# A change to a kernel

A Trainium2 kernel in raw Bass. Each change is traced through the code before it is run; then its result is given, and at the end why.

## The inputs

From the reference program:

~~~python
D_MODEL = 1024
BATCH = 1
SEQ = 1024
DEPTH = 1
CHUNK = 64
POOL_WIDTH = 512
POOL_WINDOWS = (2, 4, 8, 16)
POOL_GROUPS = len(POOL_WINDOWS)
POOL_GROUP_DIM = POOL_WIDTH // POOL_GROUPS
HEAD_DIM = 64
N_Q_HEADS = 8
N_KV_HEADS = 2
GQA_GROUP = N_Q_HEADS // N_KV_HEADS
WINDOW = 128
WINDOW_CHUNKS = WINDOW // CHUNK
ROPE_THETA = 500000.0
ROT_DIM = HEAD_DIM // 4
Q_WIDTH = N_Q_HEADS * HEAD_DIM
KV_WIDTH = N_KV_HEADS * HEAD_DIM
IN_WIDTH = POOL_WIDTH + Q_WIDTH + 2 * KV_WIDTH + 2 * D_MODEL
SPLITS = (POOL_WIDTH,
          POOL_WIDTH + Q_WIDTH,
          POOL_WIDTH + Q_WIDTH + KV_WIDTH,
          POOL_WIDTH + Q_WIDTH + 2 * KV_WIDTH,
          POOL_WIDTH + Q_WIDTH + 2 * KV_WIDTH + D_MODEL)
PEER_HEADS = 8
PEER_QDIM = 256
PEER_HALF = PEER_QDIM // 2
N_KEYS = 128
N_EXPERTS = N_KEYS * N_KEYS
PEER_TOPK = 16
PEER_BLOCK = 128
EPS = 1e-6
kernel_name = "chunk_causal_pool_swa_peer_hybrid"
_drawn_inputs = setup_inputs
def setup_inputs(seed: int = 0) -> dict:
    key = jax.random.key(seed)
    ks = jax.random.split(key, 17)
    f32 = jnp.float32
    n = lambda k, shape: jax.random.normal(k, shape, f32)
    return {
        "x": n(ks[0], (BATCH, SEQ, D_MODEL)),
        "g_mix": 1.0 + 0.02 * n(ks[1], (DEPTH, D_MODEL)),
        "w_in": n(ks[2], (DEPTH, D_MODEL, IN_WIDTH)) * D_MODEL ** -0.5,
        "w_pool_grp": n(ks[3], (DEPTH, POOL_GROUPS, POOL_GROUP_DIM, POOL_GROUP_DIM)) * POOL_GROUP_DIM ** -0.5,
        "pool_scale": 1.0 + 0.02 * n(ks[4], (DEPTH, POOL_WIDTH)),
        "attn_sinks": 0.5 * n(ks[5], (DEPTH, N_Q_HEADS)),
        "w_branch_pool": n(ks[6], (DEPTH, POOL_WIDTH, D_MODEL)) * POOL_WIDTH ** -0.5,
        "w_branch_attn": n(ks[7], (DEPTH, Q_WIDTH, D_MODEL)) * Q_WIDTH ** -0.5,
        "w_out": n(ks[8], (DEPTH, D_MODEL, D_MODEL)) * D_MODEL ** -0.5,
        "g_ffn": 1.0 + 0.02 * n(ks[9], (DEPTH, D_MODEL)),
        "w_peer_q": n(ks[10], (DEPTH, D_MODEL, PEER_HEADS * PEER_QDIM)) * D_MODEL ** -0.5,
        "peer_keys_1": n(ks[11], (DEPTH, N_KEYS, PEER_HALF)) * PEER_HALF ** -0.5,
        "peer_keys_2": n(ks[12], (DEPTH, N_KEYS, PEER_HALF)) * PEER_HALF ** -0.5,
        "expert_down": n(ks[13], (DEPTH, N_EXPERTS, D_MODEL)) * D_MODEL ** -0.5,
        "expert_up": n(ks[14], (DEPTH, N_EXPERTS, D_MODEL)) * PEER_HEADS ** -0.5,
        "g_final": 1.0 + 0.02 * n(ks[15], (D_MODEL,)),
    }
def setup_inputs(seed=0):
    import zlib
    import numpy as np
    out = dict(_drawn_inputs(seed))
    spreads = {}
    factors = {'g_mix': 2.83, 'pool_scale': 9.47, 'attn_sinks': 64.0, 'g_final': 23.536, 'g_ffn': 22.391}
    for name, (base, spread) in spreads.items():
        noise = np.random.default_rng([zlib.crc32(name.encode()), seed]).standard_normal(out[name].shape)
        drawn = base * np.exp(spread * noise) if base else spread * noise
        out[name] = __import__('jax').numpy.asarray(drawn.astype(out[name].dtype))
    for name, factor in factors.items():
        out[name] = (out[name] * factor).astype(out[name].dtype)
    return out
~~~

## The kernel

This version passes the check below. Parts that the changes do not touch are left out, as marked.

~~~python
from contextlib import ExitStack
import concourse.bass as bass
from concourse import mybir
import numpy as np
P = 128
D = 1024
KD = D // P
T = 1024
TG = 512
NG = T // TG
TT = TG // P
NBLK = T // P
# ... lines 13 to 16 left out
HD = 64
CH = 64
WK = CH + P
PH = 8
NK = 128
NPAIR = NK // 2
TOPK = 16
NSEL = PH * TOPK
EPS = 1e-6
DB = 3
ND = NBLK - DB
DT = ND * P
LEAD = (TT - DB) * P
DENSE = [*range(TT, NBLK), *range(DB, TT)]
SPLIT = ((0, 2), (2, ND))
# ... lines 32 to 35 left out
RING = 3
# ... lines 37 to 47 left out
NTILE = len(TILES)
TILE = {tile: i for i, tile in enumerate(TILES)}
# ... lines 50 to 54 left out
V_GMIX, V_GFFN, V_PSCALE = 0, KD, 2 * KD
# ... lines 56 to 59 left out
PRE = list(range(4, NPAIR, 10))
# ... lines 61 to 103 left out
    before = sum(len(ROOTS[norm]) for norm in NORMS[:NORMS.index((g, n))])
# ... lines 105 to 111 left out
def mixer(nc, io, scr):
    with ExitStack() as ctx:
# ... lines 114 to 125 left out
        def sem(name):
            return ctx.enter_context(nc.semaphore(name))
# ... lines 128 to 169 left out
        cols = place("cols", [P, 3, DT], F32, at_cols)
# ... lines 171 to 212 left out
        w_high, w_low = sem("m_w_high"), sem("m_w_low")
# ... lines 214 to 321 left out
        def _(sp):
# ... lines 323 to 325 left out
            def load_tile(n):
# ... lines 327 to 329 left out
                src = io["tiles"][i] if g < NG else io["downT"][2 * PRE[i // 2] + i % 2]
# ... lines 331 to 384 left out
        def _(pe):
            pe.sem_inc(job_full, NJ)
            pe.wait_ge(consts_in, 16 * 2)
            for g in range(NG):
# ... lines 389 to 394 left out
                def weights(*tile):
                    n = g * NTILE + TILE[tile]
                    pe.wait_ge(w_low, n + 1)
                    return whi[:, n % RING], wlo[:, n % RING]
# ... lines 399 to 402 left out
                def project(job, tile, half=None):
                    out = by_tile(begin(*job)[:])
                    w_hi, w_lo = weights(*tile)
# ... lines 406 to 507 left out
                def out_term(k, t, n):
                    out = begin("xo", t, n) if k == 0 else bank("xo", t, n)
                    ts, ds = slice(t * P, (t + 1) * P), slice(n * 512, (n + 1) * 512)
                    w_hi, w_lo = (w[:, (g * NTILE + TILE["out", k]) % RING] for w in (whi, wlo))
# ... lines 512 to 569 left out
            for n in range(3 * ND):
# ... lines 571 to 574 left out
                src = (sel_all[:, 0], gate_all[:], sel_all[:, 1])[n // ND][:, n % ND]
# ... lines 576 to 579 left out
        def _(act):
# ... lines 581 to 591 left out
            def root(g, n, of):
                act.wait_ge(var_ready, roots_until(g, n, of[0]))
                at = slice(of[0], of[-1] + 1)
                nc.scalar.activation(std[:, at], var[:, at], ACT.Sqrt).then_inc(std_ready, 1)
            def scaled(g, n, t):
                act.wait_ge(rinv_ready, roots_until(g, n, t))
                ds = part_scaled("act", g, n, t)
                nc.scalar.activation(scaled_place(g, n, t)[:, ds], x[:, t, ds], ACT.Copy,
                                     scale=rinv[:, t:t + 1]).then_inc(h_by["act"], 1)
# ... lines 601 to 634 left out
            for g in range(NG):
# ... lines 636 to 656 left out
                def expon(t):
# ... lines 658 to 666 left out
                    for hd in range(NH):
                        src = bank("sc", t, hd // 2)[:, hd % 2 * WK:(hd % 2 + 1) * WK]
                        nc.scalar.activation(pr_of(t, hd // 4)[:, hd % 4, CH:], src, ACT.Exp, bias=negm[:, hd:hd + 1], scale=HD ** -0.5,
                                             accum_out=rs[t % 2][:, hd:hd + 1]).then_inc(exp_ready, 1)
# ... lines 671 to 678 left out
                for t in range(TT):
                    wait_job(act, g, "grp", t)
                    nc.scalar.activation(ypT[:, t], bank("grp", t)[:], ACT.Copy,
                                         scale=vecs[:, V_PSCALE + t:V_PSCALE + t + 1]).then_inc(yp_ready, 1)
# ... lines 683 to 696 left out
                for m in range(KD):
                    for i, n in enumerate(("gp", "ga")):
                        src = sg[:, m, i] if m < 2 else bank(n, m)[:]
# ... lines 700 to 734 left out
                more = g + 1 < NG
# ... lines 736 to 774 left out
        def _(pool):
            own, made = [0], [0]
            def link(ins):
                own[0] += 1
                ins.then_inc(pool_own, 1)
                pool.wait_ge(pool_own, own[0])
            def tile_low(to):
                while made[0] < min(to, LAST):
                    n = made[0]
                    pool.wait_ge(w_high, n + 1)
                    nc.gpsimd.tensor_tensor(wlo[:, n % RING], raw[:, n % RING], whi[:, n % RING].bitcast(F32),
                                            ALU.subtract).then_inc(w_low, 1)
                    made[0] += 1
            def pool_mean(g, j):
                pool.wait_ge(p_ready, g * NPOOL + j + 1)
                src, lo = pT[:, j], 0
                for i in range(j + 1):
                    lo += 1 << i
                    dst = sums[:, i % 2]
                    link(nc.gpsimd.tensor_tensor(dst[:, lo:], src[:, lo:], src[:, lo - (1 << i):PAD + TG - (1 << i)], ALU.add))
                    src = dst
# ... lines 796 to 798 left out
                nc.gpsimd.tensor_tensor(pooled[:, j], src[:, PAD:], pT[:, j, PAD:], ALU.subtract).then_inc(pooled_ready, 1)
                pool.wait_ge(pooled_ready, g * NPOOL + j + 1)
            def choose(g, hd, i):
                cols = slice(hd * TOPK, (hd + 1) * TOPK)
# ... lines 803 to 809 left out
                for n in (8, 4, 2, 1):
                    dst = hit[:, :, :, 0:n] if n > 1 else sel[:, i, :, cols].unsqueeze(3)
# ... lines 812 to 820 left out
                nc.gpsimd.tensor_copy(eidx[:, :, cols], scaled).then_inc(chosen, 1)
                pool.wait_ge(chosen, g * PH + hd + 1)
            def keep_choice(g):
                pool.wait_ge(topk_done, g + 1)
                of = slice(g * TT, (g + 1) * TT)
                for name, src in (("sel1", sel[:, 0]), ("sel2", sel[:, 1]), ("eidx", eidx[:]), ("gate", gate[:])):
                    if name != "eidx" or g + 1 < NG:
                        pool.dma_start(scr[name][of].rearrange("t p n -> p t n"), src).then_inc(choice_out, 16)
# ... lines 829 to 834 left out
            nc.gpsimd.tensor_scalar(h[:, 1], x[:, 1], rinv[:, 1:2], None, ALU.mult).then_inc(h_by["pool"], 1)
            for g in range(NG):
# ... lines 837 to 872 left out
                if g + 1 == NG:
                    for hd in range(PH):
                        choose(g, hd, 0)
                        tile_low(made[0] + 1)
                        if hd == 2:
                            pool.wait_ge(lead_high, 1)
                            nc.gpsimd.tensor_tensor(*(v.rearrange("p (k n) -> p k n", k=KD) for v in (hlo[:, TT], x[:, 0])),
                                                    hT[:, :, TT].bitcast(F32), ALU.subtract).then_inc(lead_low, 1)
# ... lines 881 to 892 left out
        def _(dve):
            own = [0]
            def link(ins):
                own[0] += 1
                ins.then_inc(dve_own, 1)
                dve.wait_ge(dve_own, own[0])
# ... lines 899 to 903 left out
            def norm_start(g, n, of):
                dve.wait_ge(ssq_ready, roots_until(g, n, of[0]))
                at = slice(of[0], of[-1] + 1)
                nc.vector.tensor_scalar(var[:, at], ssq[:, at], 1.0 / D, EPS, ALU.mult, ALU.add).then_inc(var_ready, 1)
            def norm_end(g, n, of):
# ... lines 909 to 914 left out
                nc.vector.tensor_tensor(rinv[:, at], rinv[:, at], tmp[:, at], ALU.mult).then_inc(rinv_ready, 1)
            def scaled(g, n, t):
                dve.wait_ge(rinv_ready, roots_until(g, n, t))
                ds = part_scaled("dve", g, n, t)
                nc.vector.tensor_scalar(h[:, t, ds], x[:, t, ds], rinv[:, t:t + 1], None, ALU.mult).then_inc(h_by["dve"], 1)
            def turned_low(g, n, k):
# ... lines 921 to 925 left out
                nc.vector.scalar_tensor_tensor(out=hlo[:, 0:TT, k * P:(k + 1) * P], in0=by_tile(bank(*job)[:]), scalar=gain,
                                               in1=hT[:, k, 0:TT].bitcast(F32), op0=ALU.mult, op1=ALU.subtract).then_inc(hT_low, 1)
            def top16(chains):
                def step(op, first):
                    for c, (scores, masked, values, places) in enumerate(chains):
                        if not first:
                            dve.wait_ge(dve_own, done[c])
                        mark(op(scores, masked, values, places))
                        done[c] = own[0]
                done = [0] * len(chains)
# ... lines 936 to 946 left out
            def top_pairs(g, hd, values, places, to, ahead=()):
                cols = slice(hd * TOPK, (hd + 1) * TOPK)
# ... lines 949 to 966 left out
                row, low, is_last = cijf[:, 0], cijf[:, 1], spot[:, 1]
# ... lines 968 to 985 left out
            def last_choice(i):
# ... lines 987 to 989 left out
                nc.vector.tensor_reduce(sel[:, i, :, (PH - 1) * TOPK:], hit, AX.X, ALU.add).then_inc(last_chosen, 1)
            def gates_start():
                by_head = gate[:].rearrange("p t (h k) -> p t h k", h=PH)
                link(nc.vector.tensor_copy(gsm[:], by_head[:, :, :, 0]))
                nc.vector.tensor_tensor(by_head, by_head, gsm[:].unsqueeze(3).to_broadcast([P, TT, PH, TOPK]),
                                        ALU.subtract).then_inc(garg_ready, 1)
            def gates_end(g):
# ... lines 997 to 1000 left out
                nc.vector.tensor_tensor(by_head, by_head, gsm[:].unsqueeze(3).to_broadcast([P, TT, PH, TOPK]),
                                        ALU.mult).then_inc(topk_done, 1)
# ... lines 1003 to 1012 left out
            for g in range(NG):
                more = g + 1 < NG
# ... lines 1015 to 1019 left out
                for i in range(5):
# ... lines 1021 to 1025 left out
                    nc.vector.tensor_tensor(to, rot[:, 0], rot[:, 1], ALU.add).then_inc(roped, 1)
                    dve.wait_ge(roped, g * 5 + i + 1)
                sink = vecs[:, V_SINK:V_SINK + NH]
                def maxima(t):
# ... lines 1030 to 1039 left out
                    nc.vector.tensor_tensor(sarg, sink, mx, ALU.subtract).then_inc(m_ready, 1)
                    dve.wait_ge(m_ready, g * TT + t + 1)
                def ya_low(t):
                    dve.wait_ge(yaT_ready, g * TT + t + 1)
                    ts = slice(t * P, (t + 1) * P)
                    nc.vector.tensor_tensor(yalo[:, :, ts], bank("pv", t)[:].rearrange("p (j c) -> p j c", j=4),
                                            yaT[:, :, ts].bitcast(F32), ALU.subtract).then_inc(yaT_low, 1)
                def shares(t):
                    for kv in range(2):
# ... lines 1049 to 1053 left out
                        nc.vector.tensor_tensor(part, part, den[:, of].unsqueeze(2).to_broadcast([P, 4, WK]),
                                                ALU.mult).then_inc(pr_ready, 1)
# ... lines 1056 to 1059 left out
                for t in range(TT):
# ... lines 1061 to 1067 left out
                    nc.vector.scalar_tensor_tensor(out=yplo[:, t], in0=bank("grp", t)[:],
                                                   scalar=vecs[:, V_PSCALE + t:V_PSCALE + t + 1],
                                                   in1=ypT[:, t].bitcast(F32), op0=ALU.mult, op1=ALU.subtract).then_inc(yp_low, 1)
# ... lines 1071 to 1073 left out
                for m in range(KD):
# ... lines 1075 to 1079 left out
                    nc.vector.tensor_tensor(sg[:, m % 2, 0], sg[:, m % 2, 0], sg[:, m % 2, 1], ALU.add).then_inc(merged, 1)
                    dve.wait_ge(m_high, g * KD + m + 1)
                    nc.vector.tensor_tensor(mlo[:, m], sg[:, m % 2, 0], mhi(m).bitcast(F32), ALU.subtract).then_inc(m_low, 1)
# ... lines 1083 to 1097 left out
                for t in range(TT):
                    if t:
                        finish_norm(t - 1)
                    for n in range(2):
                        wait_job(dve, g, "xo", t, n)
                        part = x[:, t, n * 512:(n + 1) * 512]
                        nc.vector.tensor_tensor(part, part, bank("xo", t, n)[:], ALU.add).then_inc(x2_ready, 1)
# ... lines 1105 to 1108 left out
                if g == 0:
# ... lines 1110 to 1113 left out
                    for b in range(DB):
                        nc.vector.scalar_tensor_tensor(out=x[:, b], in0=x[:, b], scalar=rinv[:, b:b + 1], in1=gffn[:],
                                                       op0=ALU.mult, op1=ALU.mult).then_inc(h2_ready, 1)
# ... lines 1117 to 1119 left out
                for hd in range(PH):
                    if more and hd == 2:
                        norm_start(g + 1, 0, range(TT))
                    if more and hd == 3:
                        dve.wait_ge(h2_ready, DB)
# ... lines 1125 to 1136 left out
TC = 64
NTC = DT // TC
QUADS = TC // 4
SOON = 8
SPLIT_AHEAD = 16
def gate_table(nc, io, scr, kept, late):
    ROH = 4
    NQUAD = NTC * QUADS
    const, cols = kept["const"], kept["cols"]
    chunk_out, first_out = late["chunk_out"], late["first_out"]
    with ExitStack() as ctx:
        def sem(name):
            return ctx.enter_context(nc.semaphore(name))
        hot = nc.alloc_sbuf_tensor_at("hot", [P, ROH, 2, 4, P], F32, offset=kept["at_hot"])
        assert kept["at_hot"] + ROH * 2 * 4 * P * 4 <= late["split_at"]
        out = nc.alloc_sbuf_tensor_at("t_out", [P, 2, NPAIR, 2, TC], F32, offset=late["out_at"])
# ... lines 1153 to 1159 left out
        def _(sp):
            late["first_loads"](sp)
            for c in range(NTC):
                sp.wait_ge(quad_kept, QUADS * (c + 1))
                dst = scr["table"][:, :, c].rearrange("q p n -> p q n")
                src = out[:, c % 2].rearrange("p q e t -> p q (e t)")
                if c == NTC - 1:
                    sp.dma_start(dst[:, 0:SOON], src[:, 0:SOON]).then_inc(first_out, 16)
                    dst, src = dst[:, SOON:], src[:, SOON:]
                sp.dma_start(dst, src).then_inc(chunk_out[c % 2], 16)
# ... lines 1170 to 1180 left out
        def _(act):
            nc.scalar.activation(iota, const[:, C_IOTA:C_IOTA + P], ACT.Copy).then_inc(iota_ready, 1)
            for u in range(NQUAD):
# ... lines 1184 to 1186 left out
                if u + SPLIT_AHEAD == NQUAD:
                    act.wait_ge(late["tdown_in"][0], 16)
                    nc.scalar.activation(late["tdown_hi"][:, 0], late["tdown"][:, 0], ACT.Copy).then_inc(late["down_high"], 1)
                act.wait_ge(quad_done, u + 1)
                nc.scalar.activation(out[:, c % 2].rearrange("p q e t -> p t (q e)")[:, t:t + 4],
                                     banks[u % ROH][:].rearrange("p (t i) -> p t i", t=4), ACT.Copy).then_inc(quad_kept, 1)
        @block.vector
        def _(dve):
            dve.wait_ge(iota_ready, 1)
            for u in range(NQUAD):
                if u >= ROH:
                    dve.wait_ge(quad_done, u - ROH + 1)
                of = cols[:, 0:3:2, 4 * u:4 * u + 4]
                nc.vector.tensor_tensor(hot[:, u % ROH], iota.unsqueeze(1).unsqueeze(1).to_broadcast([P, 2, 4, P]),
                                        of.unsqueeze(3).to_broadcast([P, 2, 4, P]), ALU.is_equal).then_inc(hot_ready, 1)
        @block.gpsimd
        def _(pool):
            for u in range(NQUAD):
                pool.wait_ge(hot_ready, u + 1)
                of = cols[:, 1, 4 * u:4 * u + 4]
                nc.gpsimd.tensor_tensor(hot[:, u % ROH, 0], hot[:, u % ROH, 0], of.unsqueeze(2).to_broadcast([P, 4, P]),
                                        ALU.mult).then_inc(hot_weighed, 1)
            pool.wait_ge(late["down_high"], 1)
# ... lines 1210 to 1215 stand in the diff
        for k in range(NSEL)]
NROW = len(ROWS)
def row_at(kind, b, k):
    return ROWS.index((kind, b, k))
SHARE = [3 if p + 1 in PRE else 10 if p else 6 for p in range(NPAIR)]
def rows_of_pair(p):
    a, b = (sum(SHARE[:n]) * NROW // sum(SHARE) for n in (p, p + 1))
    return range(a, b)
def parts(rows, shares):
    cut = [len(rows) * sum(shares[:i]) // sum(shares) for i in range(len(shares) + 1)]
    return [rows[a:b] for a, b in zip(cut, cut[1:])]
def places_of_experts(nc, io, scr, kept, ctx):
    taken = [kept["end_h"]]
    def sb(name, shape, dt=F32):
        at = taken[0]
# ... lines 1231 to 1236 left out
    def sem(name):
        return ctx.enter_context(nc.semaphore(name))
    late = {}
    late["w"] = sb("w", [P, 2, DT])
    late["act"], late["stat"] = sb("e_act", [P, DB, NSEL]), sb("e_stat", [P, 5, ND + 1])
    by_parity = ("gates", [P, NTC, 2, TC], F32), ("w_hi", [P, 2, DT], F32R), ("w_lo", [P, 2, DT], F32R), (
# ... lines 1243 to 1249 left out
    late["up"] = sb("up", [P, RU, D])
# ... lines 1251 to 1253 left out
    assert taken[0] >= late["out_at"] + 4 * 2 * NPAIR * 2 * TC
    for name, shape, dt in (("idx", [P, DB, NSEL], I32), ("gate", [P, DB, NSEL], F32), ("x2", [P, D], F32), ("h2", [P, D], F32),
                            ("tdown", [P, 2, D], F32), ("tup", [P, 2, D], F32), ("y", [P, ND, D], F32)):
        late[name] = sb(f"e_{name}", shape, dt)
    for name in ("idx", "gate", "x2", "h2", "gfin", "y"):
# ... lines 1259 to 1262 left out
    def first_loads(sp):
        for q in range(2):
            sp.dma_start(late["tdown"][:, q], io["downT"][q]).then_inc(late["tdown_in"][q], 16)
        for q in range(2):
            sp.dma_start(late["tup"][:, q], io["up"][q * P:(q + 1) * P]).then_inc(late["tup_in"][q], 16)
        sp.dma_start(late["idx"][:], scr["eidx"][0:DB].rearrange("t p n -> p t n")).then_inc(late["idx_in"], 16)
        sp.dma_start(late["gate"][:], scr["gate"][0:DB].rearrange("t p n -> p t n")).then_inc(late["gate_in"], 16)
        for t, b in enumerate(DENSE):
            sp.dma_start(late["y"][:, t], scr["x2"][b]).then_inc(late["y_in"], 16)
        sp.dma_start(late["h2"][:], scr["h2"][0]).then_inc(late["h2_in"], 16)
        sp.dma_start(late["x2"][:], scr["x2"][0]).then_inc(late["x2_in"], 16)
    late["first_loads"] = first_loads
# ... lines 1275 to 1280 stand in the diff
    tdown, tdown_hi, tdown_lo, tup, tup_hi, tup_lo = (late[n] for n in ("tdown", "tdown_hi", "tdown_lo", "tup", "tup_hi", "tup_lo"))
    idx, act_of, gate_of, stat, x2, h2, gfin, y = (late[n] for n in ("idx", "act", "gate", "stat", "x2", "h2", "gfin", "y"))
    idx_in, gate_in, x2_in, h2_in, gfin_in, y_in, tdown_in, tup_in = (
        late[f"{n}_in"] for n in ("idx", "gate", "x2", "h2", "gfin", "y", "tdown", "tup"))
    chunk_out, first_out = late["chunk_out"], late["first_out"]
    with ExitStack() as ctx:
        def sem(name):
            return ctx.enter_context(nc.semaphore(name))
        abank = ctx.enter_context(nc.psum_tensor("abank", [P, 2, 512], F32))
        ybank = [ctx.enter_context(nc.psum_tensor(f"ybank{i}", [P, 512], F32)) for i in range(4)]
        acc = ctx.enter_context(nc.psum_tensor("acc", [P, D], F32))
        h2_row = acc
        up_in = [sem(f"up_in{i}") for i in range(RU)]
        row_used = sem("row_used")
# ... lines 1295 to 1297 left out
        acc_read = sem("acc_read")
# ... lines 1299 to 1302 left out
        rinv_ready, block_rinv, y_scaled = sem("e_rinv_ready"), sem("e_block_rinv"), sem("e_y_scaled")
        out_done, y_out = sem("out_done"), sem("y_out")
        pre_in = [sem(f"e_pre_in{i}") for i in range(2)]
        down_high, down_low = late["down_high"], late["down_low"]
        up_high, up_low = sem("up_high"), sem("up_low")
        gates_in = [sem(f"gates_in{i}") for i in range(2)]
        a_ready = sem("a_ready")
        gl_ready = sem("gl_ready")
# ... lines 1311 to 1316 stand in the diff
            def load_tdown(p, q):
                if p in PRE:
                    return
# ... lines 1320 to 1333 stand in the diff
            for q in range(2):
                load_tdown(1, q)
            sp.wait_ge(chunk_out[0], 16 * (NTC // 2))
            sp.wait_ge(chunk_out[1], 16 * (NTC // 2 - 1))
            sp.wait_ge(first_out, 16)
            load_gates(0)
            for q in range(2):
                load_tup(1, q)
# ... lines 1342 to 1346 left out
            for p in range(NPAIR):
                if p + 2 < NPAIR:
                    load_tdown(p + 2, 1)
                    load_tup(p + 2, 0)
                if p + 3 < NPAIR:
                    load_tdown(p + 3, 0)
                if p + 2 < NPAIR:
                    load_tup(p + 2, 1)
                if p + 3 < NPAIR:
                    load_gates(p + 3)
                if p + 2 in PRE:
# ... lines 1358 to 1364 stand in the diff
                            sp.wait_ge(out_done, 16 * (b + 1))
                            sp.dma_start(x2[:], scr["x2"][b + 1]).then_inc(x2_in, 16)
                    if b > 0 and row_at("dot", b - 1, NSEL - 8) in rows_of_pair(p):
                        sp.wait_ge(h2_kept, b)
                        sp.dma_start(h2[:], scr["h2"][b]).then_inc(h2_in, 16)
            for t in range(ND):
                if t == len(LAST_ROOTS[0]):
                    sp.wait_ge(normed, DB)
                    sp.dma_start(io["out"][DB - 1], x2[:]).then_inc(out_done, 16)
                if t < BY_POOL:
                    sp.wait_ge(normed_pool, t + 1)
                else:
                    sp.wait_ge(normed, DB + t - BY_POOL + 1)
                sp.dma_start(io["out"][DENSE[t]], y[:, t]).then_inc(y_out, 16)
            sp.wait_ge(out_done, 16 * DB)
            sp.wait_ge(y_out, 16 * ND)
        @block.gpsimd
        def _(pool):
            def gather(n):
                kind, b, k = ROWS[n]
                if n >= RU:
                    pool.wait_ge(row_used, n - RU + 1)
                nc.gpsimd.indirect_dma_start(up[:, n % RU], None, io["up" if kind == "up" else "down"],
                                             bass.IndirectOffsetOnAxis(idx[:, b, k:k + 1], 0)).then_inc(up_in[n % RU], 16)
            def down_rest(p, q):
                if p in PRE:
                    return
                pool.wait_ge(down_high, 2 * normal(p) + q + 1)
                nc.gpsimd.tensor_tensor(tdown_lo[:, q], tdown[:, q], tdown_hi[:, q].bitcast(F32), ALU.subtract).then_inc(down_low, 1)
            def up_rest(p, q):
                pool.wait_ge(up_high, 2 * p + q + 1)
                nc.gpsimd.tensor_tensor(tup_lo[p % 2][:, q], tup[:, q], tup_hi[p % 2][:, q].bitcast(F32),
                                        ALU.subtract).then_inc(up_low, 1)
# ... lines 1398 to 1403 left out
            for p in range(NPAIR):
                a, b, c, d = parts(rows_of_pair(p), (2, 3, 3, 2))
                for n in a:
                    gather(n)
                if p + 1 < NPAIR:
# ... lines 1409 to 1411 left out
                if p + 1 < NPAIR:
# ... lines 1413 to 1415 left out
                if p + 2 < NPAIR:
# ... lines 1417 to 1419 left out
                if p + 1 < NPAIR:
                    up_rest(p + 1, 1)
            for t in range(BY_POOL):
                pool.wait_ge(y_scaled, t + 1)
                if t == 0:
                    pool.wait_ge(gfin_in, 16)
                nc.gpsimd.tensor_tensor(y[:, t], y[:, t], gfin[:], ALU.mult).then_inc(normed_pool, 1)
        @block.tensor
        def _(pe):
            def down_half(p, q, half):
                if p in PRE:
# ... lines 1431 to 1440 stand in the diff
                    at = slice(k * P, (k + 1) * P)
# ... lines 1442 to 1452 stand in the diff
                    if n >= 2:
                        pe.wait_ge(y_added, 2 * (n - 2) + i + 1)
                    out, ds = ybank[n % 2 * 2 + i][:], slice(i * 512, (i + 1) * 512)
                    for q in range(2):
                        nc.tensor.matmul(out, w_hi[r][:, q, ts], tup_hi[r][:, q, ds], start=q == 0, stop=False)
                        nc.tensor.matmul(out, w_hi[r][:, q, ts], tup_lo[r][:, q, ds], start=False, stop=False)
                        ins = nc.tensor.matmul(out, w_lo[r][:, q, ts], tup_hi[r][:, q, ds], start=False, stop=q == 1)
                    ins.then_inc(y_ready, 1)
            for q in range(2):
                for half in range(2):
# ... lines 1463 to 1469 stand in the diff
        def _(act):
            def down_high_of(p, q):
                if p in PRE:
# ... lines 1473 to 1479 stand in the diff
                if p >= 2:
                    act.wait_ge(y_ready, 2 * ND * (p - 1))
# ... lines 1482 to 1503 stand in the diff
                    act.wait_ge(acc_read, b)
                nc.scalar.activation(h2_row[:], h2[:], ACT.Copy).then_inc(h2_kept, 1)
            def root(c, at):
                act.wait_ge(var_ready, c + 1)
                nc.scalar.activation(stat[:, 2, at], stat[:, 1, at], ACT.Sqrt).then_inc(std_ready, 1)
            def row_events(rows):
                for n in rows:
                    kind, b, k = ROWS[n]
# ... lines 1512 to 1551 stand in the diff
            def scaled(t):
                act.wait_ge(rinv_ready, 1 if t in LAST_ROOTS[0] else 2)
                nc.scalar.activation(y[:, t], y[:, t], ACT.Copy, scale=stat[:, 3, t:t + 1]).then_inc(y_scaled, 1)
            junk = [tdown[:, 0], tdown[:, 1], tup[:, 0], tup[:, 1], h2[:]]
            act.wait_ge(down_low, 2 * normal(NPAIR))
            act.wait_ge(up_low, 2 * NPAIR)
            act.wait_ge(h2_kept, DB)
            for t in LAST_ROOTS[0]:
                squares(t)
            root(DB - 1, slice(0, len(LAST_ROOTS[0])))
# ... lines 1562 to 1565 left out
            root(DB, slice(ND, ND + 1))
            root(DB + 1, slice(3, 5))
            scaled(3)
        @block.vector
        def _(dve):
            link_count = [0]
            def link(ins):
                link_count[0] += 1
                ins.then_inc(norm_own, 1)
                dve.wait_ge(norm_own, link_count[0])
            def row(n):
                kind, b, k = ROWS[n]
                dve.wait_ge(up_in[n % RU], 16 * (n // RU + 1))
                src = up[:, n % RU]
                if kind == "dot":
                    if k == 0:
                        dve.wait_ge(h2_kept, b + 1)
                    nc.vector.tensor_tensor_reduce(out=src, in0=src, in1=h2_row[:], scale=1.0, scalar=0.0, op0=ALU.mult,
                                                   op1=ALU.add, accum_out=act_of[:, b, k:k + 1]).then_inc(row_used, 1)
                    return
                if k == 0:
                    dve.wait_ge(dots_act, b + 1)
                    if b == 0:
                        dve.wait_ge(gate_in, 16)
                    nc.vector.tensor_tensor(act_of[:, b], act_of[:, b], gate_of[:, b], ALU.mult).then_inc(wts_ready, 1)
                    dve.wait_ge(wts_ready, b + 1)
# ... lines 1592 to 1601 stand in the diff
                var, std, rinv, tmp = (stat[:, i, at] for i in range(1, 5))
                dve.wait_ge(std_ready, c + 1)
                link(nc.vector.reciprocal(rinv, std))
                link(nc.vector.tensor_tensor(tmp, rinv, rinv, ALU.mult))
                link(nc.vector.tensor_tensor(tmp, tmp, var, ALU.mult))
                link(nc.vector.tensor_scalar(tmp, tmp, -0.5, 1.5, ALU.mult, ALU.add))
                nc.vector.tensor_tensor(rinv, rinv, tmp, ALU.mult).then_inc(rinv_of[at.start], 1)
            def norm_apply(at, t):
# ... lines 1610 to 1638 stand in the diff
                    dve.wait_ge(y_ready, 2 * n + i + 1)
# ... lines 1640 to 1683 stand in the diff
            for n in e:
                row(n)
            norm_root(DB - 1, slice(0, 3))
            add_y(p, ND - 1)
            for n in f:
                row(n)
            dve.wait_ge(ssq_ready, ND)
            norm_start(slice(3, 5))
            norm_root(DB + 1, slice(3, 5))
            dve.wait_ge(rinv_ready, 2)
            norm_apply(y[:, ND - 1], ND - 1)
def build(nc, io):
    scr = {n: nc.dram_tensor(f"all_{n}", shape, dt, kind="Internal").ap() for n, shape, dt in (
        ("x2", (NBLK, P, D), F32), ("h2", (DB, P, D), F32), ("h2T", (P, KD * LEAD), F32), ("pre", (NPRE, P, DT), F32),
        ("eidx", (NBLK, P, NSEL), I32), ("sel1", (NBLK, P, NSEL), F32), ("sel2", (NBLK, P, NSEL), F32),
        ("gate", (NBLK, P, NSEL), F32), ("table", (NPAIR, P, NTC, 2 * TC), F32))}
    kept = mixer(nc, io, scr)
# ... lines 1701 to 1715 left out
def constants():
    c = np.zeros((P, NCONST), np.float32)
    c[:, C_IDENT:C_IDENT + P] = np.eye(P)
    rot, half = HD // 4, HD // 8
    for base in (0, HD):
        for d in range(rot):
            c[base + (d + half) % rot, C_PERM + base + d] = 1
# ... lines 1723 to 1735 left out
    for base in (0, HD):
        table[0, base:base + rot] = np.tile(np.cos(ang).T, (2, 1))
        table[1, base:base + rot] = np.tile(np.sin(ang).T, (2, 1))
        table[1, base:base + half] *= -1
# ... lines 1740 to 1745 left out
def arrays_of(x, g_mix, w_in, w_pool_grp, pool_scale, attn_sinks, w_branch_pool, w_branch_attn, w_out, g_ffn,
# ... lines 1747 to 1750 left out
    return {
# ... lines 1752 to 1756 left out
        "down": expert_down[0], "up": expert_up[0],
        "downT": expert_down[0].reshape(NK, NK, KD, P).transpose(0, 3, 2, 1).reshape(NK, P, D),
    }
def kernel(**inputs):
# ... lines 1761 to 1764 left out
    io = {n: nc.dram_tensor(f"in_{n}", a.shape, F32, kind="ExternalInput").ap() for n, a in arrays.items()}
    io["out"] = nc.dram_tensor("out", (NBLK, P, D), F32, kind="ExternalOutput").ap()
# ... lines 1767 to 1769 left out
~~~

## The check

Each version is built for the chip and then run in the instruction-level simulator with its race detector on. The run must end, and the outputs must be finite and agree with the reference within bounds. A version can fail by a data race, a semaphore race, a deadlock, NaN or inf, wrong values, a read of memory that it has not written, or a refusal by the build. The simulator fills memory that was never written with NaN and refuses most reads of bytes that still belong to an earlier tile.

## Change 1, to the kernel above

~~~diff
--- before.py
+++ after.py
@@ -1210,6 +1210,7 @@
             nc.gpsimd.tensor_tensor(late["tdown_lo"][:, 0], late["tdown"][:, 0], late["tdown_hi"][:, 0].bitcast(F32),
                                     ALU.subtract).then_inc(late["down_low"], 1)
 RU = 8
+VAR_BEHIND, ROOT_BEHIND, RINV_BEHIND, APPLY_BEHIND = 1, 3, 5, 7
 LAST_ROOTS = ((0, 1, 2), (3, 4))
 BY_POOL = 4
 ROWS = [(kind, b, k) for b in range(DB) for kind in ("dot", "up")
@@ -1275,6 +1276,8 @@
     return late
 def normal(p):
     return p - sum(n < p for n in PRE)
+def halves(p, q, half=1):
+    return 2 * (2 * p + q) + half + 1
 def experts(nc, io, scr, kept, late):
     h2T_hi, h2T_lo = kept["hT"], kept["hlo"]
     up, gates, w, w_hi, w_lo = (late[n] for n in ("up", "gates", "w", "w_hi", "w_lo"))
@@ -1311,6 +1314,10 @@
         w_ready, w_high, w_low = sem("w_ready"), sem("w_high"), sem("w_low")
         y_ready = sem("y_ready")
         y_added = sem("y_added")
+        def down_out(half):
+            return abank[:, half, 0:(SPLIT[half][1] - SPLIT[half][0]) * P]
+        def weight_place(p, q, half):
+            return down_out(half) if p else w[:, q, SPLIT[half][0] * P:SPLIT[half][1] * P]
         block = ctx.enter_context(nc.Block())
         @block.sync
         def _(sp):
@@ -1320,14 +1327,15 @@
                 sp.wait_ge(down_low, 2 * (normal(p) - 1) + q + 1)
                 sp.dma_start(tdown[:, q], io["downT"][2 * p + q]).then_inc(tdown_in[q], 16)
             def load_pre(p, q):
-                sp.wait_ge(w_low, 2 * (p - 1) + q + 1)
+                read = PRE.index(p) and PRE[PRE.index(p) - 1]
+                sp.wait_ge(gl_ready if read else w_low, halves(read, q))
                 sp.dma_start(w[:, q], scr["pre"][2 * PRE.index(p) + q]).then_inc(pre_in[q], 16)
             def load_tup(p, q):
                 sp.wait_ge(up_low, 2 * (p - 1) + q + 1)
                 sp.dma_start(tup[:, q], up_tiles[2 * p + q]).then_inc(tup_in[q], 16)
             def load_gates(p):
                 if p >= 2:
-                    sp.wait_ge(w_ready, 2 * (p - 1))
+                    sp.wait_ge(w_ready, halves(p - 2, 1))
                 sp.dma_start(gates[p % 2][:].rearrange("p c e t -> p (c e t)"),
                              scr["table"][p].rearrange("p c n -> p (c n)")).then_inc(gates_in[p % 2], 16)
             up_tiles = io["up"].rearrange("(e p) d -> e p d", p=P)
@@ -1358,7 +1366,7 @@
                     for q in range(2):
                         load_pre(p + 2, q)
                 for b in range(DB):
-                    if row_at("up", b, NSEL - 1) in rows_of_pair(p) and p + 1 < NPAIR:
+                    if row_at("up", b, NSEL - 1) + APPLY_BEHIND in rows_of_pair(p) and p + 1 < NPAIR:
                         sp.wait_ge(normed, b + 1)
                         sp.dma_start(io["out"][b], x2[:]).then_inc(out_done, 16)
                         if b + 1 < DB:
@@ -1431,10 +1439,10 @@
                     return
                 if half == 0:
                     pe.wait_ge(down_low, 2 * normal(p) + q + 1)
-                    if q:
-                        pe.wait_ge(gl_ready, 2 * p + 1)
-                    elif p:
-                        pe.wait_ge(gl_ready, 2 * (p - 2 if p - 1 in PRE else p - 1) + 2)
+                if (p, q) == (0, 1) or (p, q) == (1, 0):
+                    pe.wait_ge(gl_ready, halves(0, 1 - q, half))
+                elif p:
+                    pe.wait_ge(w_low, halves(p, q, half) - 2)
                 a, b = SPLIT[half]
                 out = abank[:, half, 0:(b - a) * P].rearrange("p (t c) -> p t c", c=P)
                 for k in range(KD):
@@ -1442,11 +1450,10 @@
                     nc.tensor.matmul(out, tdown_hi[:, q, at], h2T_hi[:, k, a:b], start=k == 0, stop=False)
                     nc.tensor.matmul(out, tdown_hi[:, q, at], h2T_lo[:, a:b, at], start=False, stop=False)
                     ins = nc.tensor.matmul(out, tdown_lo[:, q, at], h2T_hi[:, k, a:b], start=False, stop=k == KD - 1)
-                if half == 1:
-                    ins.then_inc(a_ready, 1)
+                ins.then_inc(a_ready, 1)
             def up_product(p, t):
                 if t == 0:
-                    pe.wait_ge(w_low, 2 * (p + 1))
+                    pe.wait_ge(w_low, halves(p, 1))
                     pe.wait_ge(up_low, 2 * (p + 1))
                 r, n, ts = p % 2, ND * p + t, slice(t * P, (t + 1) * P)
                 for i in range(2):
@@ -1463,7 +1470,10 @@
                     down_half(0, q, half)
             for p in range(NPAIR):
                 for t in range(ND):
-                    if p + 1 < NPAIR and t < 4:
+                    if p == 0 and t == 0:
+                        for half in range(2):
+                            down_half(1, 0, half)
+                    elif p + 1 < NPAIR and t < 4 and (p, t) != (0, 1):
                         down_half(p + 1, t // 2, t % 2)
                     up_product(p, t)
         @block.scalar
@@ -1473,7 +1483,7 @@
                     return
                 act.wait_ge(tdown_in[q], 16 * (normal(p) + 1))
                 if p:
-                    act.wait_ge(a_ready, 2 * (normal(p) - 1) + q + 1)
+                    act.wait_ge(a_ready, halves(normal(p) - 1, q))
                 nc.scalar.activation(tdown_hi[:, q], tdown[:, q], ACT.Copy).then_inc(down_high, 1)
             def up_high_of(p, q):
                 act.wait_ge(tup_in[q], 16 * (p + 1))
@@ -1482,22 +1492,23 @@
                 if p == 1:
                     act.wait_ge(chunk_out[1], 16 * (NTC // 2))
                 nc.scalar.activation(tup_hi[p % 2][:, q], tup[:, q], ACT.Copy).then_inc(up_high, 1)
-            def expert_gelu(p, q):
+            def expert_gelu(p, q, half):
+                cols = slice(SPLIT[half][0] * P, SPLIT[half][1] * P)
+                src, dst = down_out(half), weight_place(p, q, half)
                 if p in PRE:
-                    act.wait_ge(pre_in[q], 16 * (PRE.index(p) + 1))
-                    nc.scalar.activation(w[:, q], w[:, q], ACT.Gelu_apprx_tanh).then_inc(gl_ready, 1)
-                    return
-                act.wait_ge(a_ready, 2 * normal(p) + q + 1)
-                if p:
-                    act.wait_ge(w_low, 2 * (p - 1) + q + 1)
-                for half, (a, b) in enumerate(SPLIT):
-                    ins = nc.scalar.activation(w[:, q, a * P:b * P], abank[:, half, 0:(b - a) * P], ACT.Gelu_apprx_tanh)
-                ins.then_inc(gl_ready, 1)
-            def weights_high(p, q):
-                act.wait_ge(w_ready, 2 * p + q + 1)
+                    if half == 0:
+                        act.wait_ge(pre_in[q], 16 * (PRE.index(p) + 1))
+                    act.wait_ge(w_low, halves(p, q, half) - 2)
+                    src = w[:, q, cols]
+                else:
+                    act.wait_ge(a_ready, halves(normal(p), q, half))
+                nc.scalar.activation(dst, src, ACT.Gelu_apprx_tanh).then_inc(gl_ready, 1)
+            def weights_high(p, q, half):
+                cols = slice(SPLIT[half][0] * P, SPLIT[half][1] * P)
+                act.wait_ge(w_ready, halves(p, q, half))
                 if p >= 2:
                     act.wait_ge(y_ready, 2 * ND * (p - 1))
-                nc.scalar.activation(w_hi[p % 2][:, q], w[:, q], ACT.Copy).then_inc(w_high, 1)
+                nc.scalar.activation(w_hi[p % 2][:, q, cols], weight_place(p, q, half), ACT.Copy).then_inc(w_high, 1)
             def keep_h2(b):
                 act.wait_ge(h2_in, 16 * (b + 1))
                 if b:
@@ -1512,40 +1523,43 @@
                     if kind == "dot" and k == NSEL - 1:
                         act.wait_ge(row_used, n + 1)
                         nc.scalar.activation(act_of[:, b], act_of[:, b], ACT.Gelu_apprx_tanh).then_inc(dots_act, 1)
-                    if kind == "up" and k == NSEL - 1:
-                        if b + 1 < DB:
-                            keep_h2(b + 1)
-                        root(b, slice(ND, ND + 1))
+                    if kind == "up" and k == NSEL - 1 and b + 1 < DB:
+                        keep_h2(b + 1)
+                    for done in range(DB - 1):
+                        if n == row_at("up", done, NSEL - 1) + ROOT_BEHIND:
+                            root(done, slice(ND, ND + 1))
             down_high_of(0, 1)
             for q in range(2):
                 up_high_of(0, q)
             for q in range(2):
-                expert_gelu(0, q)
+                for half in range(2):
+                    expert_gelu(0, q, half)
                 down_high_of(1, q)
             for q in range(2):
-                weights_high(0, q)
+                for half in range(2):
+                    weights_high(0, q, half)
             keep_h2(0)
-            for p in range(NPAIR):
-                a, b = parts(rows_of_pair(p), (5, 5))
-                if p + 1 < NPAIR:
-                    up_high_of(p + 1, 0)
-                if p + 1 == NPAIR:
-                    break
+            for p in range(NPAIR - 1):
+                a, b, c, d, e = parts(rows_of_pair(p), (2, 3, 3, 1, 1))
+                up_high_of(p + 1, 0)
+                expert_gelu(p + 1, 0, 0)
                 row_events(a)
-                if p + 1 < NPAIR:
-                    expert_gelu(p + 1, 0)
+                weights_high(p + 1, 0, 0)
+                row_events(b)
+                expert_gelu(p + 1, 0, 1)
                 if p + 2 < NPAIR:
                     down_high_of(p + 2, 0)
-                if p + 1 < NPAIR:
-                    up_high_of(p + 1, 1)
-                    weights_high(p + 1, 0)
-                row_events(b)
-                if p + 1 < NPAIR:
-                    expert_gelu(p + 1, 1)
+                up_high_of(p + 1, 1)
+                weights_high(p + 1, 0, 1)
+                row_events(c)
+                expert_gelu(p + 1, 1, 0)
+                weights_high(p + 1, 1, 0)
+                row_events(d)
+                row_events(e)
+                expert_gelu(p + 1, 1, 1)
                 if p + 2 < NPAIR:
                     down_high_of(p + 2, 1)
-                if p + 1 < NPAIR:
-                    weights_high(p + 1, 1)
+                weights_high(p + 1, 1, 1)
             def squares(t):
                 act.wait_ge(y_added, 2 * (ND * (NPAIR - 1) + t + 1))
                 nc.scalar.activation(junk[t], y[:, t], ACT.Square, accum_out=stat[:, 0, t:t + 1]).then_inc(ssq_ready, 1)
@@ -1592,10 +1606,31 @@
                     nc.vector.tensor_scalar(acc[:], src, act_of[:, b, 0:1], None, ALU.mult).then_inc(row_used, 1)
                 else:
                     dve.wait_ge(row_used, n)
-                    nc.vector.scalar_tensor_tensor(out=acc[:], in0=src, scalar=act_of[:, b, k:k + 1], in1=acc[:],
-                                                   op0=ALU.mult, op1=ALU.add).then_inc(row_used, 1)
-                if k == NSEL - 1:
-                    finish_block(n, b)
+                    ins = nc.vector.scalar_tensor_tensor(out=acc[:], in0=src, scalar=act_of[:, b, k:k + 1], in1=acc[:],
+                                                         op0=ALU.mult, op1=ALU.add)
+                    if k < NSEL - 1:
+                        ins.then_inc(row_used, 1)
+                    else:
+                        link(ins)
+                        add_block(b)
+                        nc.vector.tensor_tensor_reduce(out=src, in0=x2[:], in1=x2[:], scale=1.0, scalar=0.0, op0=ALU.mult,
+                                                       op1=ALU.add, accum_out=stat[:, 0, ND:ND + 1]).then_inc(row_used, 1)
+            def row_and_norm(n):
+                row(n)
+                for b in range(DB - 1):
+                    since = n - row_at("up", b, NSEL - 1)
+                    if since == VAR_BEHIND:
+                        dve.wait_ge(row_used, row_at("up", b, NSEL - 1) + 1)
+                        norm_start(slice(ND, ND + 1))
+                    if since == RINV_BEHIND:
+                        norm_root(b, slice(ND, ND + 1))
+                    if since == APPLY_BEHIND:
+                        apply_block(b)
+                if n + 1 == NROW:
+                    dve.wait_ge(row_used, NROW)
+                    norm_start(slice(ND, ND + 1))
+                    norm_root(DB, slice(ND, ND + 1))
+                    apply_block(DB - 1)
             def norm_start(at):
                 nc.vector.tensor_scalar(stat[:, 1, at], stat[:, 0, at], 1.0 / D, EPS, ALU.mult, ALU.add).then_inc(var_ready, 1)
             def norm_root(c, at):
@@ -1610,29 +1645,27 @@
                 nc.vector.scalar_tensor_tensor(out=at, in0=at, scalar=stat[:, 3, t:t + 1], in1=gfin[:],
                                                op0=ALU.mult, op1=ALU.mult).then_inc(normed, 1)
             rinv_of = {ND: block_rinv, 0: rinv_ready, 3: rinv_ready}
-            def finish_block(n, b):
-                dve.wait_ge(row_used, n + 1)
+            def add_block(b):
                 dve.wait_ge(x2_in, 16 * (b + 1))
-                link(nc.vector.tensor_tensor(x2[:], x2[:], acc[:], ALU.add))
-                nc.vector.tensor_tensor_reduce(out=acc[:], in0=x2[:], in1=x2[:], scale=1.0, scalar=0.0, op0=ALU.mult,
-                                               op1=ALU.add, accum_out=stat[:, 0, ND:ND + 1]).then_inc(acc_read, 1)
+                nc.vector.tensor_tensor(x2[:], x2[:], acc[:], ALU.add).then_inc(acc_read, 1)
                 dve.wait_ge(acc_read, b + 1)
+            def apply_block(b):
                 if b == 0:
                     dve.wait_ge(gfin_in, 16)
-                at = slice(ND, ND + 1)
-                norm_start(at)
-                norm_root(b + (b + 1 == DB), at)
                 dve.wait_ge(block_rinv, b + 1)
                 norm_apply(x2[:], ND)
-            def weights(p, q):
-                if q == 0:
+            def weights(p, q, half):
+                a, b = SPLIT[half]
+                if q == 0 and half == 0:
                     dve.wait_ge(gates_in[p % 2], 16 * (p // 2 + 1))
-                dve.wait_ge(gl_ready, 2 * p + q + 1)
-                by = w[:, q].rearrange("p (c t) -> p c t", t=TC)
-                nc.vector.tensor_tensor(by, by, gates[p % 2][:, :, q], ALU.mult).then_inc(w_ready, 1)
-            def weights_rest(p, q):
-                dve.wait_ge(w_high, 2 * p + q + 1)
-                nc.vector.tensor_tensor(w_lo[p % 2][:, q], w[:, q], w_hi[p % 2][:, q].bitcast(F32), ALU.subtract).then_inc(w_low, 1)
+                dve.wait_ge(gl_ready, halves(p, q, half))
+                by = weight_place(p, q, half).rearrange("p (c t) -> p c t", t=TC)
+                nc.vector.tensor_tensor(by, by, gates[p % 2][:, a * P // TC:b * P // TC, q], ALU.mult).then_inc(w_ready, 1)
+            def weights_rest(p, q, half):
+                cols = slice(SPLIT[half][0] * P, SPLIT[half][1] * P)
+                dve.wait_ge(w_high, halves(p, q, half))
+                nc.vector.tensor_tensor(w_lo[p % 2][:, q, cols], weight_place(p, q, half), w_hi[p % 2][:, q, cols].bitcast(F32),
+                                        ALU.subtract).then_inc(w_low, 1)
             def add_y(p, t):
                 n = ND * p + t
                 for i in range(2):
@@ -1640,44 +1673,48 @@
                     part = y[:, t, i * 512:(i + 1) * 512]
                     nc.vector.tensor_tensor(part, part, ybank[n % 2 * 2 + i][:], ALU.add).then_inc(y_added, 1)
             for q in range(2):
-                weights(0, q)
+                for half in range(2):
+                    weights(0, q, half)
             for q in range(2):
-                weights_rest(0, q)
+                for half in range(2):
+                    weights_rest(0, q, half)
             dve.wait_ge(y_in, 16 * ND)
-            for p in range(NPAIR):
-                more = p + 1 < NPAIR
+            for p in range(NPAIR - 1):
+                a, b, c, d, e, f, g = parts(rows_of_pair(p), (2, 1, 2, 1, 2, 1, 1))
                 if p:
                     add_y(p - 1, ND - 1)
-                if not more:
-                    break
-                a, b, c, d, e = parts(rows_of_pair(p), (3, 2, 1, 3, 1))
                 for n in a:
-                    row(n)
+                    row_and_norm(n)
+                weights(p + 1, 0, 0)
+                for n in b:
+                    row_and_norm(n)
                 add_y(p, 0)
-                for n in b:
-                    row(n)
-                if more:
-                    weights(p + 1, 0)
+                weights_rest(p + 1, 0, 0)
                 for n in c:
-                    row(n)
+                    row_and_norm(n)
+                weights(p + 1, 0, 1)
+                for n in d:
+                    row_and_norm(n)
                 add_y(p, 1)
-                if more:
-                    weights_rest(p + 1, 0)
-                for n in d:
-                    row(n)
+                weights_rest(p + 1, 0, 1)
+                for n in e:
+                    row_and_norm(n)
+                weights(p + 1, 1, 0)
+                for n in f:
+                    row_and_norm(n)
                 add_y(p, 2)
-                for n in e:
-                    row(n)
-                if more:
-                    weights(p + 1, 1)
+                weights_rest(p + 1, 1, 0)
+                for n in g:
+                    row_and_norm(n)
+                weights(p + 1, 1, 1)
                 add_y(p, 3)
-                if more:
-                    weights_rest(p + 1, 1)
+                weights_rest(p + 1, 1, 1)
+            add_y(NPAIR - 2, ND - 1)
             p = NPAIR - 1
             *ahead, e, f = parts(rows_of_pair(p), (3, 3, 2, 4, 2, 2))
             for t, rows in enumerate(ahead):
                 for n in rows:
-                    row(n)
+                    row_and_norm(n)
                 add_y(p, t)
             dve.wait_ge(ssq_ready, 3)
             norm_start(slice(0, 3))
~~~

### Trace

1. The hunks in order.
 - New constants `VAR_BEHIND, ROOT_BEHIND, RINV_BEHIND, APPLY_BEHIND = 1, 3, 5, 7`.
 - `halves(p, q, half)` = 4p + 2q + half + 1.
 - `down_out` and `weight_place`: weights live in `abank` (one bank per half) except pair 0, which stays in SBUF `w`.
 - `load_pre` and `load_gates` thresholds on `w_low`, `gl_ready`, `w_ready`.
 - SP stores a finished block 7 rows later.
 - PE: `down_half` waits and `a_ready` per half; at p = 0, t = 0 both halves of (1,0).
 - ACT: `expert_gelu`, `weights_high` per half, the `a_ready` wait of `down_high_of` by `halves`; `root(b)` moved to 3 rows behind; loop re-cut in five parts.
 - DVE: last up row of a block now sums, adds to `x2` and squares; the norm moves into `row_and_norm`; `finish_block` goes; loop re-cut in seven parts; last pair's `ahead` rows call `row_and_norm`.

2. Facts: ND = 5, DT = 640, SPLIT = (0,2),(2,5), PRE = 4,14,…,54, NROW = 3·2·128 = 768 by the `ROWS` loop over `DB`, kinds and `NSEL`. SHARE sums to 6 + 6·3 + 57·10 = 594.

3. Can PE overwrite a bank still in use? Pair 0 drains each half by gelu into `w`, and (0,1) and (1,0) wait `gl_ready` at `halves(0, 1 - q, half)`: 1, 2 and 3, 4, the previous reader of the same half. Later, (1,1,0) waits `w_low` >= 7 − 2 = 5, which is `weights_rest(1,0,0)`; (2,0,1) waits 10 − 2 = 8, which is (1,1,1). Pair 5 after PRE pair 4 waits halves(5,0,0) − 2 = 19 = (4,1,0), which also used the bank. PRE gelu has the same wait. Within a half the chain PE, ACT, DVE, ACT, DVE is joined by `a_ready`, `gl_ready`, `w_ready`, `w_high`, `w_low`. The PSUM page asks for guarding by bank and quadrant; these waits supply it.

4. Operands: `weights` has one PSUM input and an fp32 PSUM output, `weights_rest` one PSUM input; the Trainium skill's PSUM page allows VectorE one PSUM tensor input. Widths are 256 and 384 fp32, under 512; gate slices are 0:4 and 4:10 chunks of 64. Legal.

5. `w`: `load_pre(4, q)` waits `w_low` >= halves(0,q) = 2 or 4, the last read of pair 0's half 1. `load_pre(14, q)` waits `gl_ready` >= halves(4,q), the last read of pre 4. `load_gates(3)` waits `w_ready` >= halves(1,1) = 8. All match the reader they guard.

6. Does the new interleave stall early? At p = 0 PE issues (1,0,0) and (1,0,1), then up(0,0) with `w_low` >= 4. ACT gelu(1,0,0) needs `a_ready` 5, present. DVE does `weights(1,0,0)`, `add_y(0,0)`, then rest on `w_high` 5. PE's (1,1,0) needs `w_low` 5, after up(0,1); (1,1,1) needs 6, which comes after `add_y(0,1)`, whose product is already issued. `add_y(0,2)` follows `weights(1,1,0)`, whose product precedes up(0,2). A middle trip p = 21 keeps this order: (22,0,0) needs 89 − 2 = 87. No cycle.

7. Block 0 ends at row 255. Pair 21 holds rows 248–260. ACT cuts at 2, 6, 10, 11, 13: row 255 is in c, row 258 in d. DVE cuts at 2, 3, 6, 7, 10, 11, 13: 255–257 in e, 259–260 in g. `keep_h2(1)` waits `acc_read` 1 from row 255; row 256 waits `h2_kept` 2 and then runs `norm_start`; ACT `root(0)` at 258; `norm_root(0)` at 260; `apply_block(0)` at 262 in pair 22, where SP waits `normed` 1. The order closes.

8. Block 1 ends at 511 in pair 42 (501–513), with 514–517 in pair 43. ACT `root(1)` at 514 is in its part b; DVE `norm_root` at 516 is in e, after `var_ready` 2 at row 512. Apply at 518 lies in pair 44. Closes too.

9. The final stt no longer raises `row_used`; the squaring reduce does, one increment per row as before, after `link(ins)` and `dve.wait_ge(acc_read, b + 1)`. Its junk output goes to `src`, whose next gather waits on `row_used`. `acc` is free for `keep_h2` after `acc_read`. Clean.

10. Now the last pair. `rows_of_pair(63)` starts at 584·768 // 594 = 755, so 755–767, 13 rows. `parts(..., (3, 3, 2, 4, 2, 2))` cuts at 2, 4, 6, 9, 11, 13: ahead takes 755–763, e = 764, 765, f = 766, 767. Who runs block 2's norm? The code is in `row_and_norm` under `if n + 1 == NROW:`, so only for n = 767. But the printed tail after the hunk is still `for n in e:` / `row(n)` and `for n in f:` / `row(n)`. `row(767)` does the sum, `add_block(2)` and the reduce, and stops. The removed `finish_block(n, b)` was what `row` called; with it go the third block's `norm_start`, `norm_root(b + (b + 1 == DB), at)`, and `norm_apply`.

11. Could another increment supply it? `var_ready` is raised in the printed code only by `norm_start`: 1 and 2 from blocks 0 and 1, 3 from `norm_start(slice(0, 3))`, 4 from `norm_start(slice(3, 5))`. ACT's roots want `c + 1`: `root(DB - 1)` 3; `root(DB, slice(ND, ND + 1))` 4, met by the wrong increment, so it takes the root of block 1's old variance; `root(DB + 1, slice(3, 5))` 5, which never comes.

12. DVE after f: `norm_start(slice(3, 5))`, then `norm_root(DB + 1, ...)` with `dve.wait_ge(std_ready, c + 1)` = 5. `std_ready` ends at 4. DVE waits on ACT, ACT waits on a fifth `var_ready` that no remaining DVE instruction makes. SP also waits `normed` >= DB = 3, with only blocks 0 and 1 counted before the halt. ACT lines between the first and second root are left out, but the missing increment belongs to DVE, whose tail is printed whole.

13. Ranking: the per-half machinery and the delayed norms of blocks 0 and 1 hold in every trip traced. The final block's norm sits in a function that row 767 never enters, on every schedule. The first root mismatch gives no wrong output yet, since no apply of block 2 follows; the run is forecast to stop with ACT and DVE waiting for ever, before the last stores.

Verdict before the run: it deadlocks (chance of passing: 4 in 100).

### Result

The version deadlocked.

~~~text
DeadlockException: Deadlock detected!
simulate(): machine quiescent with 14 timeline(s) still parked — deadlock:
  Core 0: ACT is stuck at I-28489 (Activation, kernel.py:1519): e_var_ready (Sem208) is 4 and must be >= 5. Everything found on this core that adds to it has run; DVE I-32850 (TensorScalarPtr, kernel.py:1635) is the last in program order.
  Core 0: DVE is stuck at I-32852 (Reciprocal, kernel.py:1639): e_std_ready (Sem209) is 4 and must be >= 5. ACT I-28489 (Activation, kernel.py:1519) would add 1, but 
~~~

## Trying a fix

Steps 10 to 12 found it: ACT at I-28489 wants `e_var_ready` 5 and has 4; DVE at I-32852 wants `e_std_ready` 5 and has 4. Row 767 must enter `row_and_norm`; the `e` rows 764 and 765 meet none of its conditions, so only `f` changes.

~~~diff
--- before.py
+++ after.py
@@ -1724,5 +1724,5 @@
             add_y(p, ND - 1)
             for n in f:
-                row(n)
+                row_and_norm(n)
             dve.wait_ge(ssq_ready, ND)
             norm_start(slice(3, 5))
~~~

Row 767 now raises `var_ready` to 4, `root(DB)` answers with `std_ready` 4, and `norm_start(slice(3, 5))` supplies the fifth count. `apply_block(2)` gives `normed` 3 before the last y part makes it 4, as SP expects. `add_y(p, ND - 1)` still precedes the wait, so the squares ACT likely runs in lines 1562 to 1565 can finish. The remaining risk is a race or wrong value that the deadlock hid; none shows in the printed waits. Chance of passing: 91 in 100.

The patched version passed the check.

The run confirms that sending row 767 through `row_and_norm` supplies the missing norm; it was not run on a chip. The patch cures the fault: block 2 gets its norm and apply before its own store, with the order the first kernel had, and nothing of the change is given up. The wait for `row_used` at `NROW` and the same three norm calls, written after the f loop, would also serve. The squares that the forecast placed in lines 1562 to 1565 are a guess, marked likely there.

## Why change 1 failed

The deciding rule, from the code: each ACT `root` waits for one more `var_ready`, so one missing `norm_start` shifts every later pairing and leaves the last wait unmet. Before the change `row` itself called `finish_block(n, b)`, so tail loops with plain `row(n)` were safe. A chip would hang too: the Trainium skill's page on debugging hangs lists unsatisfiable semaphore waits as a cause.

The trace in hindsight. The forecast was right. Step 10 decided it, by following the cut of the last pair to a loop that still calls `row`; steps 11 and 12 turned that into the two unmet waits. Recounted and holding: 594 shares, pair 21 at 248 to 260, pair 42 at 501 to 513, pair 43 at 514 to 517, pair 63 at 755 to 767, and the `halves` thresholds 5, 8, 19 and 87. The per-half bank waits and the delayed norms of blocks 0 and 1 stand unchanged in the patched version, and the check raised nothing there; that settles nothing about the chip. Step 12 noted ACT lines left out between the roots, without resting the verdict on them.

To carry over. When work is moved out of a function into a wrapper, list every call site of the old function, the tail loops too, and count the increments each semaphore still receives against the highest wait on it.
